# A change to a kernel

A Trainium2 kernel in raw Bass. Each change is traced through the code before it is run; then its result is given, and at the end why.

## The inputs

From the reference program:

~~~python
D_MODEL = 1024
BATCH = 1
SEQ = 256
DEPTH = 1
SC_WIDTH = D_MODEL // 4
SC_GROUPS = 4
SC_KERNEL = 3
SB_HEAD_DIM = 64
SB_HEADS = (D_MODEL // 4) // SB_HEAD_DIM
SB_WIDTH = SB_HEADS * SB_HEAD_DIM
SB_BLOCK = 128
SSM_INNER = D_MODEL // 2
SSM_HEAD_DIM = 64
SSM_HEADS = SSM_INNER // SSM_HEAD_DIM
SSM_GROUPS = 2
SSM_STATE = 64
SSM_CONV = 4
SSM_CHUNK = 256
SSM_CONV_DIM = SSM_INNER + 2 * SSM_GROUPS * SSM_STATE
N_BRANCH = 3
FFN_HIDDEN = -(-8 * D_MODEL // (3 * 256)) * 256
NORM_EPS = 1e-6
N_MOD = 6
PROJ_SIZES = (SC_WIDTH, SC_WIDTH, SC_WIDTH,
              SB_WIDTH, SB_WIDTH, SB_WIDTH,
              SSM_INNER, SSM_CONV_DIM, SSM_HEADS,
              D_MODEL, D_MODEL, D_MODEL)
IN_PROJ = sum(PROJ_SIZES)
MIX_WIDTH = D_MODEL
ATTN_WIDTH = MIX_WIDTH // 2
POOL_WIDTH = MIX_WIDTH - ATTN_WIDTH
N_HEADS = 8
HEAD_DIM = ATTN_WIDTH // N_HEADS
DILATED_BRANCHES = ((128, 1), (512, 4), (2048, 16))
MAX_SPAN = 2048
Q_BLOCK = 128
POOL_WINDOWS = (2, 4, 8, 16)
def setup_inputs(seed=0):
    out = dict(first_inputs(seed))
    for name, value in second_inputs(seed + 1).items():
        if name != "x":
            out[name + "_2"] = value
    return out
def setup_inputs(seed=0):
    import zlib
    import numpy as np
    out = dict(_drawn_inputs(seed))
    spreads = {}
    factors = {'ssm_conv_b': 8.0,
     'ssm_d': 6.394,
     'ssm_norm_w': 4.662,
     'b_ada_2': 5.412,
     'norm1_g_2': 5.341,
     'pool_scale_2': 3.599,
     'norm2_g_2': 3.697}
    for name, (base, spread) in spreads.items():
        noise = np.random.default_rng([zlib.crc32(name.encode()), seed]).standard_normal(out[name].shape)
        drawn = base * np.exp(spread * noise) if base else spread * noise
        out[name] = __import__('jax').numpy.asarray(drawn.astype(out[name].dtype))
    for name, factor in factors.items():
        out[name] = (out[name] * factor).astype(out[name].dtype)
    return out
~~~

## The kernel

This version passes the check below. Parts that the changes do not touch are left out, as marked.

~~~python
from contextlib import ExitStack
import numpy as np
import concourse.bass as bass
from concourse import mybir
ALU = mybir.AluOpType
ACT = mybir.ActivationFunctionType
F32 = mybir.dt.float32
F32R = mybir.dt.float32r
U32 = mybir.dt.uint32
X = mybir.AxisListType.X
P = 128
D = 1024
T = 256
NT = T // P
KC = D // P
UNIT = 2048
# ... lines 17 to 32 left out
    ORDER += [("gu", 2 * _i), ("dn", _i - 1), ("gu", 2 * _i + 1)]
ORDER += [("dn", PAIRS - 1)]
ORDER += [("qk2", j) for j in range(4)] + [("v2", 0), ("v2", 1), ("u2", 0), ("u2", 1)]
ORDER += [("wo2", j) for j in (1, 3, 0, 2)] + [("wq", j) for j in range(8)]
AT = {name: n for n, name in enumerate(ORDER)}
UNITS = len(ORDER)
SPLIT0 = AT["gu", 0]
SPLITS = AT["wo2", 1] - SPLIT0
# ... lines 41 to 46 stand in the diff
SMALL = {}
_at = 0
for _name, _n in (("c", 8), ("c2", 8), ("mod_b", 96), ("g_pre_mix", 8), ("g_pre_ffn", 8), ("g_post_mix", 8),
                  ("g_post_ffn", 8), ("norm1", 8), ("norm2", 8), ("ssm_b", 6), ("ssm_w", 24), ("sc_w", 6),
                  ("ssm_norm", 4), ("pool_scale", 4), ("ssm_d", 4), ("dt_b", 8), ("a_log", 8), ("w_dt", 64),
                  ("ident", P), ("tri", P), ("ones", P), ("suffix", P),
                  ("pool_w", 512), ("keys", 256), ("sb_keep", 384), ("sb_bias", 384), ("ssm_bias", 384),
                  ("dist", 384), ("count", 384),
# ... lines 55 to 58 left out
def build(nc, stream, mod_w, small, x, band, final_g, experts, out):
    with ExitStack() as ctx:
        start = {}
        def sb(name, n, dt=F32):
            start[name] = nc.sbuf_base
            return ctx.enter_context(nc.sbuf_tensor(name, [P, n], dt))
        def sem(name):
            return ctx.enter_context(nc.semaphore(name))
# ... lines 67 to 69 left out
        def cut(t, at, *dims):
            n = int(np.prod(dims))
            v = t[:, at:at + n]
            if len(dims) == 2:
                return v.rearrange("p (a b) -> p a b", a=dims[0])
            if len(dims) == 3:
                return v.rearrange("p (a b c) -> p a b c", a=dims[0], b=dims[1])
            return v
# ... lines 78 to 84 stand in the diff
        x_sb = sb("x_sb", NT * D)[:, :].rearrange("p (t d) -> p t d", t=NT)
        xn = sb("xn", NT * D)[:, :].rearrange("p (t d) -> p t d", t=NT)
        hT = sb("hT", KC * T)[:, :].rearrange("p (k t) -> p k t", k=KC)
        mT_flat = sb("mT", KC * T)
        mT = mT_flat[:, :].rearrange("p (k t) -> p k t", k=KC)
        diag = sb("diag", D)
        gate_row = sb("gate_row", D)
        scale_row = areaB[:, 6144:7168]
        shift_row = areaB[:, 7168:8192]
        modT = sb("modT", 96)
        cols = sb("cols", 64)
        stat = sb("stat", 64)
        dtb = sb("dtb", 192)
# ... lines 98 to 103 left out
        slot = [cut(ring, s * UNIT, UNIT) for s in range(RING)]
        gates = cut(gate_area, 0, 24, T)
        row = ([cut(gate_area, r * UNIT, UNIT) for r in range(3)] + [cut(mod_ring, r * UNIT, UNIT) for r in range(2)]
               + [cut(areaB, r * UNIT, UNIT) for r in range(4)] + [cut(ring, r * UNIT, UNIT) for r in range(3)])
        def mod_place(m):
            if 2 <= m < 5:
                return cut(gate_area, (m - 2) * UNIT, UNIT)
            if 5 <= m < MOD_EARLY:
# ... lines 112 to 118 stand in the diff
            return mod_in[m % 2], 16 * ((m - MOD_EARLY) // 2 + 1)
        xbc_raw = cut(areaA, 0, 6, T + 3)
        xbc = cut(areaA, 1554, 6, T)
        sc = cut(areaA, 3090, 6, T)
        cx = cut(areaA, 4626, 2, T + 2)
        ya = cut(areaA, 5142, 2, T)
        qk = cut(areaA, 5654, 4, T)
        v1 = cut(areaA, 6678, NT, T)
# ... lines 127 to 139 left out
        w_hi = [rounded(f"w_hi{s}", "gate_area", s * UNIT, UNIT) for s in range(RING)]
        w_lo = [rounded(f"w_lo{s}", "areaB", s * UNIT, UNIT) for s in range(RING)]
        hT_h, hT_l = rounded("hT_h", "mT", 0, KC, T), rounded("hT_l", "hT", 0, KC, T)
# ... lines 143 to 157 left out
        spread_w = [cut(mod_sum, n * FEW * P, FEW, P) for n in range(2)]
# ... lines 159 to 167 left out
        idx = sb("idx", NT * SLOTS, U32)
        gate_buf, now_buf, act_buf = sb("gate_buf", 2 * NT * TOPK), sb("now", 4 * FEW), sb("act", 4 * FEW)
# ... lines 170 to 177 left out
        c_silu = sem("c_silu")
# ... lines 179 to 204 left out
        pool_mm, pool_ev, pool_out, pool_y = sem("pool_mm"), sem("pool_ev"), sem("pool_out"), sem("pool_y")
        s_mm, s_ready = sem("s_mm"), sem("s_ready")
        top_v, top_exp, idx_ready = sem("top_v"), sem("top_exp"), sem("idx_ready")
        row_in = [sem(f"row_in{r}") for r in range(ROWS)]
        rows_open, xn_scaled, row_used, dot_done, gelu_done, spread_ready, weigh_step, y_done, pool_go = (
            sem("rows_open"), sem("xn_scaled"), sem("row_used"), sem("dot_done"), sem("gelu_done"),
            sem("spread_ready"), sem("weigh_step"), sem("y_done"), sem("pool_go"))
        out_ready, out_done = sem("out_ready"), sem("out_done")
        mod_in = [sem("mod_in0"), sem("mod_in1")]
        mod_early_in = [sem(f"mod_early_in{n}") for n in range(MOD_EARLY)]
        mod_summed, mod_used, mod_read = sem("mod_summed"), sem("mod_used"), sem("mod_read")
        mod_step = sem("mod_step")
        route_step = sem("route_step")
        acs_col_mm, acs_read = sem("acs_col_mm"), sem("acs_read")
        class Steps:
            def __init__(self, eng, s):
                self.eng, self.s, self.n = eng, s, 0
            def __call__(self, ins):
                ins.then_inc(self.s, 1)
                self.n += 1
            def wait(self, back=0):
                self.eng.wait_ge(self.s, self.n - back)
        block = ctx.enter_context(nc.Block())
        @block.sync
        def _(sp):
            n_c, n_late = SMALL["c2"][1], SMALL["pool_w"][0]
            sp.dma_start(sm[:, 0:n_c], small[:, 0:n_c]).then_inc(c_in, 16)
            for m in range(MOD_EARLY):
                sp.dma_start(mod_place(m), mod_w[m]).then_inc(mod_arrived(m)[0], 16)
# ... lines 234 to 240 left out
            def load(i, s, split):
# ... lines 242 to 246 left out
                sp.dma_start(slot[s], stream[bass.ds(RING * i + s, 1)].rearrange("o p n -> p (o n)"))\
                    .then_inc(w_in[s], 16)
            edge, edge2 = (SPLIT0 + RING) // RING, (SPLIT0 + SPLITS + RING) // RING
            with sp.Fori(1, edge) as i:
# ... lines 251 to 254 left out
            with sp.Fori(edge + 1, edge2) as i:
# ... lines 256 to 258 left out
            with sp.Fori(edge2, UNITS // RING) as i:
# ... lines 260 to 266 left out
        def _(pe):
# ... lines 268 to 272 left out
            def mod_sum_over_partitions(m, columns=None):
                for b in range(2):
                    o = columns[b] if columns else ps[:, BM, 2 * m + b:2 * m + b + 1]
                    at = T * sum_place(m) + b * P
                    last = mm(o, mod_sum[:, at:at + P], c_("ones", 0, 1),
                              start=True, stop=True)
                last.then_inc(mod_used, 1)
            def mod_units(*ms):
                for m in ms:
                    pe.wait_ge(mod_summed, m + 1)
                    if m in MOD_READS:
                        pe.wait_ge(mod_read, MOD_READS.index(m) + 1)
                    mod_sum_over_partitions(m)
            def gemm_T(w, bank, rhs, new=None):
                for b in range(2):
                    for k in range(KC):
                        if new is not None and b == 0:
                            hT_chunk(new, k)
                        at = (b * KC + k) * P
                        last = mm(ps[:, bank, b * T:(b + 1) * T], w[:, at:at + P], rhs[:, k, :],
                                  start=(k == 0), stop=(k == KC - 1))
# ... lines 294 to 304 left out
            def gemm3_T(w, bank, new=None):
                for b in range(2):
                    for k in range(KC):
                        if new is not None and b == 0:
                            hT_chunk(new, k)
                        at = (b * KC + k) * P
                        last = mm3(ps[:, bank, b * T:(b + 1) * T], [v[:, at:at + P] for v in w],
                                   [v[:, k, :] for v in hT_parts], k == 0, k == KC - 1)
# ... lines 313 to 323 left out
            def transposes(n):
                for t in range(NT):
                    pe.wait_ge(xn_ready, NT * n + t + 1)
                    for k in range(KC):
# ... lines 328 to 346 left out
            def wide(kind, j, lhs, late_first=False):
                w = arrived(kind, j)
                bank = B3 + 2 * (j // 2)
                for t in range(NT):
                    for k in range(4):
                        kk = 4 * (j % 2) + k
                        last = mm(ps[:, bank + t, :], lhs[:, kk, t * P:(t + 1) * P], w[:, 512 * k:512 * k + 512],
                                  start=(kk == (4 if late_first else 0)), stop=(kk == (3 if late_first else KC - 1)),
# ... lines 355 to 357 left out
            mod_units(0, 1)
            transposes(0)
            mod_units(*range(2, 8))
            for j in range(3):
                proj_T("xbc", j)
            for t in range(NT):
                for k in range(KC):
                    last = mm(ps[:, BX, 8 * t:8 * t + 8], hT[:, k, t * P:(t + 1) * P],
                              c_("w_dt", 8 * k, 8 * k + 8), start=(k == 0), stop=(k == KC - 1))
# ... lines 367 to 373 left out
            for t in range(NT):
                for k in range(KC):
                    last = mm(ps[:, bank, t * T:(t + 1) * T], hT[:, k, t * P:(t + 1) * P], w[:, k * T:(k + 1) * T],
                              start=(k == 0), stop=(k == KC - 1))
            last.then_inc(unit_done, 1)
            def sb_scores(h, part, stop):
                r = slice(64 * (h % 2), 64 * (h % 2) + 64)
                q, k = qk[r, h // 2, :], qk[r, 2 + h // 2, :]
# ... lines 382 to 388 stand in the diff
                last = sb_scores(h, 1, True)
# ... lines 390 to 400 stand in the diff
                        sb_scores(h, 0, False)
                        mm(ps[:, B3 + h, P:T], c_("ones"), sbl[:, h, T:T + P], start=False, stop=False)
                        mm(ps[:, B3 + h, 0:T], c_("suffix"), sbl[:, h, 0:T], start=False, stop=True)
                        sb_scores(h, 1, False)
                        last = mm(ps[:, B3 + h, T:T + P], c_("suffix"), sbl[:, h, T:T + P], start=False, stop=True)
                    last.then_inc(sb_sum, 1)
                if j == 4:
                    for t in range(NT):
# ... lines 409 to 422 left out
                if j == 6:
# ... lines 424 to 430 left out
                        last = mm(o[:, P:T], v1[:, 1, 64 * h:64 * h + 64], sba[:, h, T:T + P], start=False, stop=True,
                                  skip_group_check=True)
                    last.then_inc(sb_out, 1)
                    pe.wait_ge(a_ready, 2)
                    lo = SMALL["tri"][0]
                    for h in range(8):
                        o = ps[:, B3 + h // 2, (h % 2) * T:(h % 2) * T + T]
                        mm(o, a_rep[:, h, :], sm[:, lo:lo + T], start=True, stop=True)
# ... lines 439 to 445 stand in the diff
                        r = slice(64 * g, 64 * g + 64)
                        mm(ps[:, B3 + g, 0:T], xbc[r, 4, 0:P], xbc[r, 5, :], start=True, stop=True)
                        last = mm(ps[:, B3 + g, T:T + P], xbc[r, 4, P:T], xbc[r, 5, P:T], start=True, stop=True)
                    last.then_inc(bc_mm, 1)
                if j == 8:
                    pe.wait_ge(w_ready, 16)
                    for h in range(8):
                        r = slice(64 * (h % 2), 64 * (h % 2) + 64)
                        b = h // 2
                        o = ps[r, B3 + 2 + b // 2, (b % 2) * T:(b % 2) * T + T]
                        mm(o, x_tok[:, 0, 64 * h:64 * h + 64], decay[:, h, 0:T], start=True, stop=True)
# ... lines 457 to 463 stand in the diff
                    for g in range(2):
                        for b in range(2):
# ... lines 466 to 472 stand in the diff
            pe.wait_ge(yc_ready, 1)
            for j in range(4):
                if j == 1:
                    pe.wait_ge(row_ready, 2)
                if j >= 2:
                    pe.wait_ge(merged, j - 1)
                w = arrived("br", j)
                banks = (3, 4, 5) if j % 2 == 0 else (6, 7, 0)
                at = 0
                for n, (y, kc) in enumerate(((ya, 2), (yb, 2), (yc, 4))):
                    for b in range(2):
                        for k in range(kc):
                            last = mm(ps[:, banks[n], b * T:(b + 1) * T], w[:, at:at + P], y[:, k, :],
                                      start=(k == 0), stop=(k == kc - 1))
                            at += P
                last.then_inc(unit_done, 1)
# ... lines 489 to 496 stand in the diff
            def down(w, first, final):
                for f in range(2):
                    for t in range(NT):
                        for n in range(2):
                            cols_f = slice(f * D + 512 * n, f * D + 512 * n + 512)
                            last = mm3(ps[:, B3 + 2 * n + t, :],
                                       [v[:, f, t * P:(t + 1) * P] for v in (hid_h, hid_l)],
                                       [v[:, cols_f] for v in w], first and f == 0, final and f == 1,
                                       skip_group_check=True)
                last.then_inc(unit_done, 1)
            gate_up(0, 0)
# ... lines 508 to 518 stand in the diff
                    pe.wait_ge(lo_dve, 3 * i + (u0 - SPLIT0 + 1 - 6))
                    pe.wait_ge(lo_pool, 3 * i + (u0 - SPLIT0 + 1 - 6))
                    return w_hi[u0 % RING], w_lo[u0 % RING]
                w = parts_of(0)
                pe.wait_ge(hid_ready, 2 * i - 1)
                gemm3_T(w, 0).then_inc(unit_done, 1)
                for n in range(2):
                    pe.wait_ge(mod_summed, 2 * i + (25 + n))
                    mod_sum_over_partitions(n, [ps[:, BM, bass.ds(4 * i + (48 + 2 * n + b), 1)] for b in range(2)])
# ... lines 528 to 531 left out
            mod_units(46, 47)
# ... lines 533 to 543 left out
            def token_major(kind, bank):
                for j in range(2):
                    w = parts(kind, j)
                    for t in range(NT):
                        for k in range(4):
                            kk = 4 * j + k
                            last = mm3(ps[:, bank + t, :], [v[:, kk, t * P:(t + 1) * P] for v in hT_parts],
                                       [v[:, 512 * k:512 * k + 512] for v in w], kk == 0, kk == KC - 1)
# ... lines 552 to 660 left out
        def _(act):
            step = Steps(act, act_step)
# ... lines 663 to 675 left out
            def hT_part(n):
                for k in (0, 1, 4, 5):
                    act.wait_ge(x_T, KC // 2 * n + k // 2 + 1)
                    src = ps[:, B3 + k // 2, (k % 2) * T:(k % 2) * T + T]
                    act.wait_ge(col_ready, (1, 3, 4, 8)[n])
                    scale, bias = (cols[:, c + k:c + k + 1] for c in (16 * n, 16 * n + 8))
# ... lines 682 to 698 left out
            A(cols[:, 48:64], c_("c", 0, 16), ACT.Silu).then_inc(c_silu, 1)
# ... lines 700 to 724 left out
            step.wait()
            step(A(sbl, sbl, ACT.Exp, scale=-1.0))
            step.wait()
# ... lines 728 to 770 left out
            with act.Fori(1, PAIRS) as i:
# ... lines 772 to 859 left out
                gelu(g)
                if g % GROUPS == 5 and g // GROUPS < HEADS - 1:
                    gate_exp(g // GROUPS + 1)
                if g == HEADS * GROUPS - 2:
                    last_square(0)
            last_square(1)
            for t in range(NT):
                act.wait_ge(mean_sq, 7 + t)
                A(stat[:, 44 + t:45 + t], stat[:, 60 + t:61 + t], ACT.Sqrt).then_inc(root, 1)
        @block.gpsimd
        def _(pool):
            def load_mods(m0, m1):
                with pool.Fori(m0 // 2, m1 // 2) as i:
                    for n in range(2):
                        pool.wait_ge(mod_summed, 2 * i + (n - 1))
                        pool.sem_inc(pool_go, 1)
# ... lines 876 to 882 stand in the diff
                pool.dma_start(cut(mod_ring, (m % 2) * UNIT, UNIT),
                               mod_w[bass.ds(i * 2 + m, 1)].rearrange("o p n -> p (o n)")).then_inc(mod_in[m % 2], 16)
            def split_lo(u, i=0):
                s = u % RING
                pool.wait_ge(hi_ready, i * RING + (u - SPLIT0 + 1))
                nc.gpsimd.tensor_tensor(w_lo[s][:, HALF:], slot[s][:, HALF:], w_hi[s][:, HALF:].bitcast(F32),
                                        ALU.subtract).then_inc(lo_pool, 1)
            def hT_split(n):
                for m, k in enumerate((0, 1, 4, 5)):
# ... lines 892 to 909 stand in the diff
                load_mod(29, i)
                split_lo(SPLIT0 + 6 - 3, i)
                split_lo(SPLIT0 + 7 - 3, i)
            pool.dma_start(cut(areaA, 4096, 2048), band).then_inc(band_in, 16)
            for u in range(AT["dn", PAIRS - 1], AT["qk2", 2]):
                split_lo(u)
            hT_split(2)
            for u in range(AT["qk2", 2], SPLIT0 + SPLITS):
# ... lines 918 to 921 left out
            for n in range(HEADS * NT * TOPK):
# ... lines 923 to 930 left out
                pool.indirect_dma_start(row[n % ROWS], None, experts,
                                        bass.IndirectOffsetOnAxis(ap=idx[:, n:n + 1], axis=0))\
                    .then_inc(row_in[n % ROWS], 16)
        @block.vector
        def _(dve):
            V = nc.vector
            step = Steps(dve, dve_step)
            def rstd(n, pieces):
# ... lines 939 to 941 left out
                if pieces == 2:
                    step(V.tensor_tensor(stat[:, 8 * (n % 4) + 4:8 * (n % 4) + 6], src,
                                         stat[:, 8 * (n % 4) + 2:8 * (n % 4) + 4], ALU.add))
                    step.wait()
                    src = stat[:, 8 * (n % 4) + 4:8 * (n % 4) + 6]
                V.tensor_scalar(stat[:, 48 + 2 * (n % 8):50 + 2 * (n % 8)], src, 1.0 / D, EPS, ALU.mult, ALU.add)\
# ... lines 948 to 951 left out
                step.wait()
# ... lines 953 to 956 left out
            def hT_part(n):
                dve.wait_ge(col_ready, (1, 3, 4, 8)[n])
                for k in (2, 3, 6, 7):
                    dve.wait_ge(x_T, KC // 2 * n + k // 2 + 1)
                    src = ps[:, B3 + k // 2, (k % 2) * T:(k % 2) * T + T]
                    scale, bias = (cols[:, c + k:c + k + 1] for c in (16 * n, 16 * n + 8))
                    ins = V.tensor_scalar(hT[:, k, :], src, scale, bias, ALU.mult, ALU.add)
                    if n in (1, 2):
                        step(ins)
                        step(V.tensor_scalar(hT_h[:, k, :], src, scale, bias, ALU.mult, ALU.add))
                        step.wait()
                        ins = V.tensor_tensor(hT_l[:, k, :], hT[:, k, :], hT_h[:, k, :].bitcast(F32), ALU.subtract)
                    ins.then_inc(hT_dve, 1)
            def mod_products(places, first, vec, wait_for):
                o = [mod_sum[:, n * T:(n + 1) * T] for n in (first, first + 1)]
                for k in range(KC):
                    for n in range(2):
                        w = places[n].rearrange("p (k c) -> p k c", k=KC)[:, k, :]
                        if k == 0:
                            ins = V.tensor_scalar(o[n], w, vec[:, k:k + 1], None, ALU.mult)
                        else:
                            wait_for(1 if k < KC - 1 or n == 0 else 0)
                            ins = V.scalar_tensor_tensor(out=o[n], in0=w, scalar=vec[:, k:k + 1], in1=o[n],
                                                         op0=ALU.mult, op1=ALU.add)
                        if k < KC - 1:
                            yield ins
                        else:
                            ins.then_inc(mod_summed, 1)
            def split_lo(u, i=0):
                s = u % RING
                dve.wait_ge(hi_ready, i * RING + (u - SPLIT0 + 1))
                V.tensor_tensor(w_lo[s][:, 0:HALF], slot[s][:, 0:HALF], w_hi[s][:, 0:HALF].bitcast(F32),
                                ALU.subtract).then_inc(lo_dve, 1)
            def mod_units(m0, m1):
                for m in range(m0, m1, 2):
# ... lines 992 to 998 stand in the diff
                    for ins in mod_products([mod_place(m), mod_place(m + 1)], sum_place(m), vec, step.wait):
                        step(ins)
            def modulation(m0, m1):
                dve.wait_ge(mod_used, m1)
                V.tensor_tensor(modT[:, 2 * m0:2 * m1], ps[:, BM, 2 * m0:2 * m1], c_("mod_b", 2 * m0, 2 * m1),
                                ALU.add).then_inc(mod_read, 1)
                dve.wait_ge(mod_read, MOD_READS.index(m1) + 1)
            ident8 = c_("ident").unsqueeze(1).to_broadcast([P, 8, P])
            diag3 = diag[:, :].rearrange("p (k n) -> p k n", k=8)
            def spread(n, vec):
                if n:
                    dve.wait_ge(row_mm, 2 * n)
                V.tensor_tensor(diag3, ident8, vec.unsqueeze(2).to_broadcast([P, 8, P]), ALU.mult)\
                    .then_inc(diag_ready, 1)
            def residual(n, r, rows):
                dve.wait_ge(row_ready, rows)
                for t in range(NT):
# ... lines 1016 to 1023 left out
                    step.wait()
                    V.tensor_tensor(x_sb[:, t, :], x_sb[:, t, :], xn[:, t, :], ALU.add).then_inc(res_done, 1)
            step(V.memset(xbc_raw[:, :, 0:3], 0.0))
            step(V.memset(cx[:, :, 0:2], 0.0))
            mod_units(0, 2)
            normalise(0, rstd(0, 1))
            mod_units(2, 8)
            dve.wait_ge(small_in, 16)
            modulation(0, 8)
            step(V.scalar_tensor_tensor(out=cols[:, 0:8], in0=modT[:, 8:16], scalar=1.0, in1=c_("g_pre_mix"),
                                        op0=ALU.add, op1=ALU.mult))
            step.wait()
            V.tensor_copy(cols[:, 8:16], modT[:, 0:8]).then_inc(col_ready, 1)
            dve.wait_ge(col_ready, 1)
            hT_part(0)
            for k in range(4):
                for b in range(6):
# ... lines 1041 to 1045 left out
                    else:
                        step.wait(5)
                        ins = V.scalar_tensor_tensor(out=xbc[:, b, :], in0=xbc_raw[:, b, k:k + T], scalar=w,
                                                     in1=xbc[:, b, :], op0=ALU.mult, op1=ALU.add)
                        if k < 3:
                            step(ins)
                        else:
                            ins.then_inc(conv_done, 1)
                if k == 2:
                    step.wait()
            dt, a, ea = dtb[:, 0:16], dtb[:, 16:32], dtb[:, 32:40]
            mag, e, u, l, lin = dtb[:, 48:64], dtb[:, 64:80], dtb[:, 80:96], dtb[:, 96:112], dtb[:, 112:128]
            dve.wait_ge(dt_mm, 1)
            step(V.tensor_tensor(lin.rearrange("p (t h) -> p t h", t=NT),
                                 ps[:, BX, 0:16].rearrange("p (t h) -> p t h", t=NT),
                                 c_("dt_b").unsqueeze(1).to_broadcast([P, NT, 8]), ALU.add))
            step.wait()
# ... lines 1063 to 1068 stand in the diff
            step(V.scalar_tensor_tensor(out=dtb[:, 128:144], in0=u, scalar=-1.0, in1=e, op0=ALU.add,
                                        op1=ALU.subtract))
            step(V.reciprocal(dtb[:, 144:160], u))
            step.wait()
            step(V.scalar_tensor_tensor(out=dtb[:, 160:176], in0=dtb[:, 128:144], scalar=-1.0, in1=dtb[:, 144:160],
                                        op0=ALU.mult, op1=ALU.mult))
            dve.wait_ge(dt_log, 1)
            dve.wait_ge(dt_lin, 2)
            step(V.tensor_tensor(lin, lin, l, ALU.add))
            step.wait()
            step(V.tensor_tensor(dt, lin, dtb[:, 160:176], ALU.add))
            step.wait()
# ... lines 1081 to 1089 left out
            step.wait()
            for k in range(3):
                for b in range(2):
                    w = c_("sc_w", 3 * b + k, 3 * b + k + 1)
                    if k == 0:
                        step(V.tensor_scalar(ya[:, b, :], cx[:, b, 0:T], w, None, ALU.mult))
                    else:
                        step.wait(1)
                        step(V.scalar_tensor_tensor(out=ya[:, b, :], in0=cx[:, b, k:k + T], scalar=w,
# ... lines 1099 to 1105 stand in the diff
                step(V.scalar_tensor_tensor(out=sbl[:, h, :], in0=ps[:, B3 + h, 0:384], scalar=0.0,
                                            in1=sbl[:, h, :], op0=ALU.max, op1=ALU.add))
            step.wait()
# ... lines 1109 to 1121 stand in the diff
                col = ps[:, B3 + h // 2, (h % 2) * T:(h % 2) * T + T]
                V.scalar_tensor_tensor(out=decay[:, h, 0:T], in0=col, scalar=dtb[:, 176 + h:177 + h],
                                       in1=c_("ssm_bias", 0, T), op0=ALU.subtract, op1=ALU.add).then_inc(dec_arg, 1)
                V.scalar_tensor_tensor(out=decay[:, h, T:384], in0=col[:, P:T], scalar=dtb[:, 184 + h:185 + h],
                                       in1=c_("ssm_bias", T, 384), op0=ALU.subtract, op1=ALU.add)\
                    .then_inc(dec_arg, 1)
            dve.wait_ge(bc_mm, 1)
            for h in range(8):
                if h % 4 == 0:
                    dve.wait_ge(dec_exp, h // 4 + 1)
                for t, (lo, hi) in enumerate(((0, T), (T, 384))):
# ... lines 1133 to 1139 stand in the diff
                                            in1=ps[:, B3 + 2 + b // 2, (b % 2) * T:(b % 2) * T + T],
                                            op0=ALU.mult, op1=ALU.add))
            step.wait()
# ... lines 1143 to 1149 stand in the diff
            dve.wait_ge(yroot, 1)
            step(V.reciprocal(ysq[:, 0:2, :], ysq[:, 0:2, :]))
            step.wait()
            for b in range(4):
                ins = V.scalar_tensor_tensor(out=yc[:, b, :], in0=yc[:, b, :], scalar=c_("ssm_norm", b, b + 1),
                                             in1=ysq[:, b // 2, :], op0=ALU.mult, op1=ALU.mult)
                if b < 3:
                    step(ins)
            step.wait()
            ins.then_inc(yc_ready, 1)
            modulation(8, 20)
            step(V.tensor_tensor(modT[:, 16:24], modT[:, 16:24], c_("g_post_mix"), ALU.mult))
            step.wait()
            spread(0, modT[:, 16:24])
# ... lines 1164 to 1169 stand in the diff
                    dve.wait_ge(evac, 23)
                banks = (3, 4, 5) if j % 2 == 0 else (6, 7, 0)
                pr = prod[3 * (j % 2):3 * (j % 2) + 3]
                for n in range(3):
                    step(V.tensor_tensor(pr[n], ps[:, banks[n], :].rearrange("p (b t) -> p b t", b=2),
                                         gates[:, 8 * n + 2 * j:8 * n + 2 * j + 2, :], ALU.mult))
                step.wait()
# ... lines 1177 to 1183 stand in the diff
            dve.wait_ge(res_done, 2)
            normalise(1, rstd(2, 1))
            hT_part(1)
            def hidden(f, i=0):
                dve.wait_ge(silu_done, i * 2 + (f + 1))
                up = ps[:, f, T:2 * T]
                V.tensor_tensor(hid[:, f, :], sg[:, f, :], up, ALU.mult).then_inc(hid_step, 1)
                V.tensor_tensor(hid_h[:, f, :], sg[:, f, :], up, ALU.mult).then_inc(hid_step, 1)
                dve.wait_ge(hid_step, i * 4 + (2 * f + 2))
                V.tensor_tensor(hid_l[:, f, :], hid[:, f, :], hid_h[:, f, :].bitcast(F32), ALU.subtract)\
# ... lines 1194 to 1204 stand in the diff
                hidden(0, i)
                dve.wait_ge(mod_used, 2 * i + 26)
# ... lines 1207 to 1213 stand in the diff
                hidden(1, i)
                split_lo(SPLIT0 + 6 - 3, i)
                split_lo(SPLIT0 + 7 - 3, i)
            modulation(20, 48)
            step(V.tensor_tensor(modT[:, 40:48], modT[:, 40:48], c_("g_post_ffn"), ALU.mult))
            step(V.scalar_tensor_tensor(out=cols[:, 32:40], in0=modT[:, 56:64], scalar=1.0, in1=c_("norm1"),
                                        op0=ALU.add, op1=ALU.mult))
            step.wait()
            V.tensor_copy(cols[:, 40:48], modT[:, 48:56]).then_inc(col_ready, 1)
# ... lines 1223 to 1230 left out
            V.scalar_tensor_tensor(out=modT[:, 80:88], in0=modT[:, 80:88], scalar=1.0, in1=c_("norm2"),
                                   op0=ALU.add, op1=ALU.mult).then_inc(col_ready, 2)
            dve.wait_ge(col_ready, 6)
            V.tensor_copy(cols[:, 48:56], modT[:, 80:88]).then_inc(col_ready, 1)
            V.tensor_copy(cols[:, 56:64], modT[:, 72:80]).then_inc(col_ready, 1)
            for b in range(2):
# ... lines 1237 to 1239 left out
                for n in range(4):
                    slope = 2.0 ** (-(4 * b + n + 1))
                    ins = V.scalar_tensor_tensor(out=pexp[:, n, :], in0=c_("dist"), scalar=-8.0 * slope,
                                                 in1=ps[:, B3 + n, 0:384], op0=ALU.mult, op1=ALU.add)
                    if n < 3:
                        step(ins)
                ins.then_inc(at_read, 1)
                step.wait()
# ... lines 1248 to 1251 left out
                step.wait()
# ... lines 1253 to 1257 left out
                step.wait()
                for t, (lo, hi) in enumerate(((0, P), (P, 384))):
                    step(V.tensor_reduce(stat[:, 16 + 4 * t:20 + 4 * t], pnrm[:, :, lo:hi], X, ALU.add))
                step.wait()
                step(V.reciprocal(stat[:, 16:24], stat[:, 16:24]))
                step.wait()
                for t, (lo, hi) in enumerate(((0, P), (P, 384))):
                    ins = V.tensor_tensor(pnrm[:, :, lo:hi], pnrm[:, :, lo:hi],
                                          stat[:, 16 + 4 * t:20 + 4 * t].unsqueeze(2).to_broadcast([P, 4, hi - lo]),
                                          ALU.mult)
                    if t == 0:
                        step(ins)
                step.wait()
                ins.then_inc(at_p, 1)
# ... lines 1272 to 1281 left out
            def own(ins):
                ins.then_inc(route_step, 1)
# ... lines 1284 to 1302 left out
            def route_keys(h, t):
# ... lines 1304 to 1310 left out
                own(V.tensor_tensor(cand[:, t, :].rearrange("p (i j) -> p i j", i=TOPK),
                                    sv[:, 2 * t, :].unsqueeze(2).to_broadcast([P, TOPK, TOPK]),
                                    sv[:, 2 * t + 1, :].unsqueeze(1).to_broadcast([P, TOPK, TOPK]), ALU.add))
                settled()
            def route_pairs(h, t):
# ... lines 1316 to 1333 left out
                for p in range(2):
                    own(V.tensor_reduce(pick[p][:, part], onehot[p][:, part, :], X, ALU.add))
                settled()
                at = NT * TOPK * h + TOPK * t
                V.scalar_tensor_tensor(out=idx[:, at:at + TOPK], in0=pick[0][:, part], scalar=float(P),
                                       in1=pick[1][:, part], op0=ALU.mult, op1=ALU.add).then_inc(idx_ready, 1)
# ... lines 1340 to 1342 left out
            def gates_of(h):
                z = stat[:, 0:NT]
                dve.wait_ge(top_exp, h + 1)
                V.tensor_reduce(z, gate_h[h % 2], X, ALU.add).then_inc(weigh_step, 1)
# ... lines 1347 to 1352 left out
            def dot_products(g):
                t = g % GROUPS // (GROUPS // NT)
                for r in range(FEW):
# ... lines 1356 to 1358 left out
                    V.tensor_tensor_reduce(u, u, xn[:, t, :], 1.0, 0.0, ALU.mult, ALU.add,
# ... lines 1360 to 1369 left out
            def last_residual(t):
# ... lines 1371 to 1373 left out
                step.wait()
                V.tensor_tensor(x_sb[:, t, :], x_sb[:, t, :], y_tmp, ALU.add).then_inc(res_done, 1)
                dve.wait_ge(res_done, 7 + t)
            dve.sem_inc(rows_open, 1)
# ... lines 1378 to 1382 left out
            dve.wait_ge(x_T, 4 * KC // 2)
            for y, op in ((scale_row, ALU.mult), (shift_row, ALU.add)):
                for t in range(NT):
                    step(V.tensor_tensor(xn[:, t, :], xn[:, t, :], y, op))
                step.wait()
            dve.sem_inc(xn_scaled, 1)
# ... lines 1389 to 1407 left out
            def last_norm(t):
                dve.wait_ge(sq_sum, 17 + t)
                V.tensor_scalar(stat[:, 60 + t:61 + t], stat[:, 16 + t:17 + t], 1.0 / D, EPS, ALU.mult, ALU.add)\
# ... lines 1411 to 1414 left out
                step.wait()
# ... lines 1416 to 1423 left out
def _t_units(w):
    w = w.reshape(KC, P, -1, 2, P).transpose(2, 1, 3, 0, 4)
    return w.reshape(w.shape[0], P, UNIT)
def _m_units(w):
    n = w.shape[1] // 512
    return w.reshape(2, 4, P, n, 512).transpose(3, 0, 2, 1, 4).reshape(2 * n, P, UNIT)
def _pair_blocks(w):
    k = w.shape[0] // P
    return w.reshape(k, P, KC // 2, 2, P).transpose(2, 1, 3, 0, 4).reshape(KC // 2, P, -1)
def _mod_units(w):
    return w.reshape(KC, P, -1, T).transpose(2, 1, 0, 3).reshape(-1, P, UNIT)
# ... lines 1435 to 1455 left out
def kernel(**inputs):
# ... lines 1457 to 1459 left out
    for name in ("mod_w", "mod_b", "g_pre_mix", "g_post_mix", "g_pre_ffn", "g_post_ffn", "w_in", "sc_conv_w",
# ... lines 1461 to 1469 left out
    gu = f["w_ffn_in"].reshape(KC, P, 2, FB, P).transpose(3, 1, 2, 0, 4).reshape(FB, P, UNIT)
    w2 = f["w_in_2"]
    kinds = {
        "xbc": _t_units(part["xbc"]), "sc": _t_units(part["sc"]),
        "qk": np.concatenate([_t_units(part["q"]), _t_units(part["k"])]),
        "v": part["v"].reshape(KC, P, T).transpose(1, 0, 2).reshape(1, P, UNIT),
# ... lines 1476 to 1478 left out
        "dn": f["w_ffn_out"].reshape(PAIRS, 2, P, D).transpose(0, 2, 1, 3).reshape(PAIRS, P, UNIT),
# ... lines 1480 to 1485 left out
    pieces = {
# ... lines 1487 to 1496 left out
        "w_dt": part["dt"].reshape(KC, P, 8).transpose(1, 0, 2).reshape(P, 64),
# ... lines 1498 to 1502 left out
    arrays = {
        "stream": stream, "mod_w": np.concatenate([_mod_units(f["mod_w"]), _mod_units(f["w_ada_2"])]),
# ... lines 1505 to 1516 left out
~~~

## The check

Each version is built for the chip and then run in the instruction-level simulator with its race detector on. The run must end, and the outputs must be finite and agree with the reference within bounds. A version can fail by a data race, a semaphore race, a deadlock, NaN or inf, wrong values, a read of memory that it has not written, or a refusal by the build. The simulator fills memory that was never written with NaN and refuses most reads of bytes that still belong to an earlier tile.

## Change 1, to the kernel above

~~~diff
--- before.py
+++ after.py
@@ -41,6 +41,7 @@
 HALF = 3 * UNIT // 4
 MODS = 48
 MOD_EARLY = 8
+MOD_FRONT = 28
 MOD_READS = [8, 20, 48]
 def DONE(kind, j):
     return AT[kind, j] + 1
@@ -78,7 +79,7 @@
         ring = sb("ring", RING * UNIT)
         mod_ring = sb("mod_ring", 2 * UNIT)
         gate_area = sb("gate_area", 24 * T)
-        mod_sum = sb("mod_sum", 4 * T)
+        mod_sum = sb("mod_sum", 8 * T)
         areaA = sb("areaA", 8216)
         areaB = sb("areaB", 9728)
         sm = sb("small", SMALL_N)
@@ -112,7 +113,9 @@
                 return cut(areaB, (m - 5) * UNIT, UNIT)
             return cut(mod_ring, (m % 2) * UNIT, UNIT)
         def sum_place(m):
-            return m % 4 if m < 24 else m % 2
+            if m < MOD_EARLY:
+                return m % 4
+            return m % 8 if m < MOD_FRONT else m % 2
         def mod_arrived(m):
             if m < MOD_EARLY:
                 return mod_early_in[m], 16
@@ -382,7 +385,6 @@
                 if part == 0:
                     return mm(ps[:, B3 + h, 0:T], k[:, 0:P], q[:, :], start=True, stop=stop)
                 return mm(ps[:, B3 + h, T:T + P], k[:, P:T], q[:, P:T], start=True, stop=stop)
-            mod_units(8, 9)
             pe.wait_ge(evac, 8)
             for h in range(4):
                 sb_scores(h, 0, True)
@@ -390,11 +392,10 @@
             last.then_inc(sb_z, 1)
             for j in range(2):
                 proj_T("z", j)
-            mod_units(10, 11)
             for j in range(12):
                 proj_T("gl", j)
                 if j == 3:
-                    mod_units(12, 13)
+                    mod_units(*range(8, 12))
                 if j == 2:
                     pe.wait_ge(sb_lk, 1)
                     for h in range(4):
@@ -439,7 +440,7 @@
                         last = mm(o[:, P:T], a_rep[:, 8 + h, :], c_("tri"), start=False, stop=True,
                                   skip_group_check=True)
                     last.then_inc(acs_mm, 1)
-                    mod_units(14, 15)
+                    mod_units(*range(12, 16))
                 if j == 7:
                     pe.wait_ge(dec_arg, 16)
                     for g in range(2):
@@ -457,7 +458,6 @@
                         last = mm(o[:, P:T], x_tok[:, 1, 64 * h:64 * h + 64], decay[:, h, T:T + P], start=False, stop=True,
                                   skip_group_check=True)
                     last.then_inc(y_mm, 1)
-                    mod_units(16, 17)
                 if j == 9:
                     pe.wait_ge(ysq_ready, 1)
                     pe.wait_ge(sb_y, 1)
@@ -466,7 +466,7 @@
                             last = mm(ps[:, BX, g * T:(g + 1) * T], c_("ones"), ysq[:, 2 * g + b, :], start=(b == 0),
                                       stop=(b == 1))
                     last.then_inc(ysum_mm, 1)
-                    mod_units(18, 19)
+            mod_units(*range(16, 20))
             pe.wait_ge(yms, 1)
             broadcast_row(0)
             pe.wait_ge(ya_ready, 1)
@@ -489,8 +489,7 @@
             pe.wait_ge(merged, 4)
             for j in range(4):
                 wide("wo", j, mT)
-                if j in (0, 2):
-                    mod_units(20 + j, 21 + j)
+            mod_units(*range(20, MOD_FRONT))
             transposes(1)
             def gate_up(j, bank):
                 gemm3_T(parts("gu", j), bank, 1 if j == 0 else None).then_inc(unit_done, 1)
@@ -508,11 +507,9 @@
             gate_up(1, 1)
             pe.wait_ge(hid_ready, 1)
             gate_up(2, 0)
-            mod_units(24, 25)
             pe.wait_ge(hid_ready, 2)
             down(parts("dn", 0), True, False)
             gate_up(3, 1)
-            mod_units(26, 27)
             with pe.Fori(2, PAIRS) as i:
                 def parts_of(n):
                     u0 = AT["gu", 4] + n
@@ -876,7 +873,7 @@
                         pool.dma_start(cut(mod_ring, n * UNIT, UNIT),
                                        mod_w[bass.ds(2 * i + n, 1)].rearrange("o p n -> p (o n)"))\
                             .then_inc(mod_in[n], 16)
-            load_mods(MOD_EARLY, 24)
+            load_mods(MOD_EARLY, MOD_FRONT + 2)
             def load_mod(m, i=0):
                 pool.wait_ge(mod_summed, i * 2 + (m - 1))
                 pool.sem_inc(pool_go, 1)
@@ -892,18 +889,12 @@
                     pool.wait_ge(hTh_act, 4 * (n - 1) + m + 1)
                     nc.gpsimd.tensor_tensor(hT_l[:, k, :], hT[:, k, :], hT_h[:, k, :].bitcast(F32),
                                             ALU.subtract).then_inc(hT_lo, 1)
-            load_mod(24)
-            load_mod(25)
             split_lo(SPLIT0)
             split_lo(SPLIT0 + 1)
             hT_split(1)
             split_lo(SPLIT0 + 2)
-            load_mod(26)
-            load_mod(27)
             split_lo(SPLIT0 + 3)
             split_lo(SPLIT0 + 4)
-            load_mod(28)
-            load_mod(29)
             with pool.Fori(1, PAIRS - 1) as i:
                 split_lo(SPLIT0 + 5 - 3, i)
                 load_mod(28, i)
@@ -992,7 +983,7 @@
                     if m == 0:
                         dve.wait_ge(c_silu, 1)
                     elif m >= 4:
-                        dve.wait_ge(mod_used, m - 2 if m < 24 else m)
+                        dve.wait_ge(mod_used, m - 2 if m < MOD_EARLY else max(MOD_EARLY, m - 6))
                     for n in range(2):
                         dve.wait_ge(*mod_arrived(m + n))
                     vec = cols[:, 48 + 8 * (m // 24):56 + 8 * (m // 24)]
@@ -1063,6 +1054,7 @@
             V.scalar_tensor_tensor(out=mag, in0=lin, scalar=-1.0, in1=lin, op0=ALU.mult, op1=ALU.max)\
                 .then_inc(dt_lin, 1)
             V.tensor_scalar(lin, lin, 0.0, None, ALU.max).then_inc(dt_lin, 1)
+            mod_units(8, 10)
             dve.wait_ge(dt_exp, 1)
             V.tensor_scalar(u, e, 1.0, None, ALU.add).then_inc(dt_one, 1)
             dve.wait_ge(dt_one, 1)
@@ -1099,7 +1091,7 @@
                                                     in1=ya[:, b, :], op0=ALU.mult, op1=ALU.add))
             step.wait()
             V.tensor_tensor(ya, ya, sc[:, 0:2, :], ALU.mult).then_inc(ya_ready, 1)
-            mod_units(8, 12)
+            mod_units(10, 12)
             z4 = ps[:, B3:B3 + 4, 0:384]
             dve.wait_ge(sb_log, 1)
             for h in range(4):
@@ -1109,13 +1101,14 @@
             dve.wait_ge(late_in, 16)
             V.tensor_tensor(sbl, sbl, c_("sb_keep").unsqueeze(1).to_broadcast([P, 4, 384]), ALU.mult)\
                 .then_inc(sb_lk, 1)
-            mod_units(12, 14)
+            mod_units(12, 16)
             dve.wait_ge(sb_sum, 1)
             V.tensor_tensor(sba, z4, c_("sb_bias").unsqueeze(1).to_broadcast([P, 4, 384]), ALU.add)\
                 .then_inc(sb_arg, 1)
+            mod_units(16, 20)
             dve.wait_ge(acs_col_mm, 1)
             V.tensor_copy(dtb[:, 176:192], ps[:, BX, 0:16]).then_inc(acs_read, 1)
-            mod_units(14, 16)
+            mod_units(20, 22)
             dve.wait_ge(acs_mm, 1)
             dve.wait_ge(acs_read, 1)
             for h in range(8):
@@ -1133,7 +1126,7 @@
                     V.scalar_tensor_tensor(out=decay[:, h, lo:hi], in0=decay[:, h, lo:hi],
                                            scalar=dt[:, 8 * t + h:8 * t + h + 1], in1=ps[:, B3 + h // 4, lo:hi],
                                            op0=ALU.mult, op1=ALU.mult).then_inc(w_ready, 1)
-            mod_units(16, 18)
+            mod_units(22, 24)
             dve.wait_ge(y_mm, 1)
             for b in range(4):
                 step(V.scalar_tensor_tensor(out=yc[:, b, :], in0=xbc[:, b, :], scalar=c_("ssm_d", b, b + 1),
@@ -1143,7 +1136,6 @@
             step(V.tensor_tensor(yc, yc, zg, ALU.mult))
             step.wait()
             V.tensor_tensor(ysq, yc, yc, ALU.mult).then_inc(ysq_ready, 1)
-            mod_units(18, 20)
             dve.wait_ge(ysum_mm, 1)
             V.tensor_scalar(ysq[:, 0:2, :], ps[:, BX, :].rearrange("p (b t) -> p b t", b=2), 1.0 / (2 * P), EPS, ALU.mult,
                             ALU.add).then_inc(yms, 1)
@@ -1164,6 +1156,7 @@
             step(V.scalar_tensor_tensor(out=cols[:, 16:24], in0=modT[:, 32:40], scalar=1.0, in1=c_("g_pre_ffn"),
                                         op0=ALU.add, op1=ALU.mult))
             V.tensor_copy(cols[:, 24:32], modT[:, 24:32]).then_inc(col_ready, 2)
+            mod_units(24, MOD_FRONT)
             for j in range(4):
                 dve.wait_ge(unit_done, DONE("br", j))
                 if j == 0:
@@ -1177,7 +1170,6 @@
                 step(V.tensor_tensor(pr[0], pr[0], pr[1], ALU.add))
                 step.wait()
                 V.tensor_tensor(mT[:, 2 * j:2 * j + 2, :], pr[0], pr[2], ALU.add).then_inc(merged, 1)
-            mod_units(20, 24)
             split_lo(SPLIT0)
             split_lo(SPLIT0 + 1)
             residual(0, rstd(1, 2), 2)
@@ -1194,11 +1186,9 @@
                     .then_inc(hid_ready, 1)
             split_lo(SPLIT0 + 2)
             hidden(0)
-            mod_units(24, 26)
             hidden(1)
             split_lo(SPLIT0 + 3)
             split_lo(SPLIT0 + 4)
-            mod_units(26, 28)
             with dve.Fori(1, PAIRS) as i:
                 split_lo(SPLIT0 + 5 - 3, i)
                 dve.wait_ge(unit_done, 3 * i + (AT["dn", 0] - 3 + 1))
@@ -1207,7 +1197,7 @@
                 for n in range(2):
                     dve.wait_ge(mod_in[n], 16 * i + (mod_arrived(26)[1]))
                 own = [0]
-                for ins in mod_products([mod_place(26), mod_place(27)], sum_place(26), cols[:, 56:64],
+                for ins in mod_products([mod_place(26), mod_place(27)], sum_place(MOD_FRONT), cols[:, 56:64],
                                         lambda n: dve.wait_ge(mod_step, 14 * i + (own[0] - n - 14))):
                     ins.then_inc(mod_step, 1)
                     own[0] += 1
~~~

### Trace

1. The hunks in order.
 - `MOD_FRONT = 28` is new.
 - `mod_sum` grows from 4*T to 8*T floats.
 - `sum_place` becomes m%4 below 8, m%8 for 8..27, and m%2 from 28.
 - PE: units 8..11 move to gl j=3, 12..15 to the end of j=6, 16..19 after the gl loop, 20..27 after `wo`. The calls for 24..27 in the FFN prologue go. All write bank BM and wait on `mod_summed`.
 - Pool: `load_mods` now covers units 8..29, and the six single `load_mod` calls go. Touches `mod_ring`, `mod_in`, `pool_go`.
 - DVE: the `mod_used` wait becomes max(8, m-6). The pairs 8..27 move earlier, the last before the `br` loop. The rolled loop takes `sum_place(MOD_FRONT)`.

2. Do the new slots of `mod_sum` get reused too soon? Units 4..7 use places 0..3.
 - m=8 waits `mod_used` 8, so places 0,1 are free, and 2,3 are free for m=10 as well.
 - m=12 and 14 use places 4..7, not used before.
 - m=16 waits 10 (units 8,9 read), 18 waits 12, 20 waits 14, 22 waits 16, 24 waits 18, 26 waits 20. Each is exactly the previous tenant of that place plus one.
 The top place ends at 8*256 = 2048 floats, the allocated width. PE reads `T * sum_place(m) + b * P`, through the same function, after `mod_summed` m+1.

3. Does the rolled loop agree with itself? DVE writes from `sum_place(28)` = 0, so places 0 and 1. PE calls `mod_sum_over_partitions(n, ...)` with n = 0,1, and `sum_place` gives 0 and 1. At i=1 DVE waits `mod_used` 28, so the front is fully read. PE at i=2 waits `mod_summed` 29 and 30, the sums of units 28 and 29. A middle trip, DVE i=5, waits 36 and sums units 36,37. The last trip, i=10 with PAIRS = 11 (48 units), sums 46,47, and `mod_units(46, 47)` takes them.

4. Pool counts. `Fori(4, 15)` loads m = 2i+n, waiting `mod_summed` m-1: m=8 waits 7, m=9 waits 8, m=29 waits 28. From m=10 on the previous tenant of a ring slot is m-2, whose sum is counted by m-1. On `mod_in[0]` units 8,10,...,28 make 11 arrivals, 176. DVE at i=1 waits 16 + `mod_arrived(26)[1]` = 16 + 160 = 176. The loop's `load_mod(28, 1)` fetches unit 30 after `mod_summed` 29. A slot's next DMA starts only after its predecessor was consumed, so no two in-flight DMAs share a semaphore; that matters because the Trainium skill's page on DMA says in-flight DMAs sharing one can satisfy a wait early.

5. Can DVE and PE now wait on each other? Follow DVE.
 - Units 8,9 in the dt code and 10,11 after `ya_ready` need only `mod_used` 8, reached before PE's `proj_T("xbc", j)`. ACT is delayed at `dt_one`, not blocked.
 - `sb_lk` comes after that; PE needs it at j=2, before units 8..11 at j=3. There `mod_summed` 12 is already met.
 - 12..15 need only 8. `sb_sum` comes from j=2. Then `sb_arg` is given, and 16..19 need 10 and 12, both given at j=3.
 - `acs_read` is given, and then units 20,21 wait `mod_used` 14, which PE raises only at the end of j=6.

6. Is that last wait a cycle? PE must pass j=4..6 first. It uses `a_ready` and the sb attention results; DVE's part of the latter, `sb_arg`, is already given. Every DVE line between `sb_lk` and `acs_mm` is printed, and none increments `a_ready`, so its source is not a DVE line after this block and before `acs_mm`. The next DVE signal after the sums of units 20,21, `dec_arg`, depends on `acs_mm`, which precedes the new PE units 12..15 in j=6; nothing PE needs by then can depend on it. PE then finds `mod_summed` 16 met, since DVE has summed 20. The wait closes.

7. Onwards.
 - Units 22,23 need 16, given in j=6.
 - `y_mm` and `ysum_mm` (j=8, j=9) have no modulation wait in front.
 - After the gl loop PE does 16..19 with `mod_summed` 20 met, before `wait_ge(yms, 1)` and before `broadcast_row(0)`. So `modulation(8, 20)` gets its 20, and only then is `spread(0, ...)` due.
 - 24..27 need 18 and 20, given. The `br` loop then runs, and PE's 20..27 after `wo` find `mod_summed` 28 met.
 No cycle.

8. Bank BM: can PE write while DVE reads? The PSUM page makes concurrent access to one bank and quadrant an error. `m in MOD_READS` still triggers for 8 (waits `mod_read` 1) and for 20 (waits 2), each first in its new range. `modulation(20, 48)` waits for 48, the last write. Every modulation matmul is a one-instruction group in its own column, so clearing the bank's bits loses no sum. Nothing else in the moved places has an open group in BM.

9. Do removed waits leave something else unordered? Previously Pool reached `split_lo(SPLIT0)` only after `mod_summed` 24, which came after the `br` merges; now it arrives with 28, before them. Pool writes `w_lo` in areaB, where DVE's products may lie. The remaining gate is `hi_ready` 1. The producer of `w_hi` writes gate_area, floats 0..2047 for slot 0, which hold gates 0..7; another slot would hold gates 8..15 or 16..23. DVE reads `gates[8n+2j...]` through j=3, so a correct writer of `w_hi` must already follow `merged` 4, in either version, since it never took its order from Pool. The writer's wait itself is left out. `merged` 4 also completes the reads of `pr`, and `unit_done` of `br` covers PE's y operands.

10. Later slots: `split_lo(SPLIT0 + 3)` on Pool lost the waits of `load_mod(26)` and `load_mod(27)`. It rewrites a `w_lo` slot PE read for gu 0. `hi_ready` 4 follows an overwrite of the matching `w_hi`, read by the same PE unit. The rolled loop's split uses `hi_ready` alone too.

11. PE's dropped waits: (8,9) before `sb_scores` ordered it after DVE. The score banks were last read by `hT_part(0)`, completed through the hT waits of the projections; `sb_lk` at j=2 orders everything later. In `wo`, `merged` 4 frees banks 3..6. `gate_up(2, 0)` and `gate_up(3, 1)` still follow `hid_ready` 1 and 2. DVE's `step` chains around the insertions: `dt_lin`, `dt_one` and `mod_summed` carry their own waits, and `mod_products` waits through the same `step.wait`. The vec for 24..27 stays `cols[:, 56:64]`, overwritten much later.

12. Space: 1024 more floats are 4 KiB per partition. The visible buffers come to about 50,700 floats, near 198 KiB, against about 208 KiB usable. Some constants behind the sizes are left out, so the exact total cannot be formed.

13. No fault was found. The riskiest new access is Pool's `w_lo` write into areaB, closed by `pool.wait_ge(hi_ready, ...)`; the tightest new wait is `mod_used` 14 before `acs_mm`, closed by units 12..15 in j=6. A small doubt remains over space and unseen lines. The forecast is a pass.

Verdict before the run: it passes the check (chance of passing: 83 in 100).

### Result

The version passed the check. It also gave the right result on a Trainium2 chip.

## Why change 1 passed

A near version was refused by the build:

~~~text
ValueError: I-3427: Engine Pool is invalid for TensorScalarPtr instruction. Must be DVE. A scalar_tensor_tensor runs only on the Vector engine (DVE), and the compiler refuses the program. Use nc.vector.scalar_tensor_tensor
  line 1510, in kernel: build(nc, *args, out)
  line 866, in build: @block.gpsimd
  line 903, in _: mod_product(m)
  line 894, in mod_product: ins = G.scalar_tensor_tensor(out=o, in0=w[:, k, :], scalar=vec[:, k:k + 1], in1=o,
~~~

From that version to this one (the hunks that bear on the fault; 5 others are left out):

~~~diff
--- before.py
+++ after.py
@@ -441,4 +441,5 @@
                                   skip_group_check=True)
                     last.then_inc(acs_mm, 1)
+                    mod_units(*range(12, 16))
                 if j == 7:
                     pe.wait_ge(dec_arg, 16)
@@ -458,5 +459,4 @@
                                   skip_group_check=True)
                     last.then_inc(y_mm, 1)
-                    mod_units(*range(12, 16))
                 if j == 9:
                     pe.wait_ge(ysq_ready, 1)
@@ -866,4 +866,13 @@
         @block.gpsimd
         def _(pool):
+            def load_mods(m0, m1):
+                with pool.Fori(m0 // 2, m1 // 2) as i:
+                    for n in range(2):
+                        pool.wait_ge(mod_summed, 2 * i + (n - 1))
+                        pool.sem_inc(pool_go, 1)
+                        pool.dma_start(cut(mod_ring, n * UNIT, UNIT),
+                                       mod_w[bass.ds(2 * i + n, 1)].rearrange("o p n -> p (o n)"))\
+                            .then_inc(mod_in[n], 16)
+            load_mods(MOD_EARLY, MOD_FRONT + 2)
             def load_mod(m, i=0):
                 pool.wait_ge(mod_summed, i * 2 + (m - 1))
@@ -881,26 +890,4 @@
                     nc.gpsimd.tensor_tensor(hT_l[:, k, :], hT[:, k, :], hT_h[:, k, :].bitcast(F32),
                                             ALU.subtract).then_inc(hT_lo, 1)
-            G = nc.gpsimd
-            p_step = Steps(pool, pool_step)
-            def mod_product(m):
-                o = mod_sum[:, T * sum_place(m):T * sum_place(m) + T]
-                w = mod_place(m).rearrange("p (k c) -> p k c", k=KC)
-                vec = cols[:, 48 + 8 * (m // 24):56 + 8 * (m // 24)]
-                pool.wait_ge(*mod_arrived(m))
-                pool.wait_ge(mod_used, m - 3 if m < 12 else m - 7)
-                p_step(G.tensor_scalar(o, w[:, 0, :], vec[:, 0:1], None, ALU.mult))
-                for k in range(1, KC):
-                    p_step.wait()
-                    ins = G.scalar_tensor_tensor(out=o, in0=w[:, k, :], scalar=vec[:, k:k + 1], in1=o,
-                                                 op0=ALU.mult, op1=ALU.add)
-                    if k < KC - 1:
-                        p_step(ins)
-                ins.then_inc(mod_summed, 1)
-            pool.wait_ge(c_silu, 1)
-            load_mod(MOD_EARLY)
-            load_mod(MOD_EARLY + 1)
-            for m in range(MOD_EARLY, MOD_POOL):
-                mod_product(m)
-                load_mod(m + 2)
             split_lo(SPLIT0)
             split_lo(SPLIT0 + 1)
@@ -997,5 +984,5 @@
                         dve.wait_ge(c_silu, 1)
                     elif m >= 4:
-                        dve.wait_ge(mod_used, m - 2)
+                        dve.wait_ge(mod_used, m - 2 if m < MOD_EARLY else max(MOD_EARLY, m - 6))
                     for n in range(2):
                         dve.wait_ge(*mod_arrived(m + n))
@@ -1068,4 +1055,5 @@
                 .then_inc(dt_lin, 1)
             V.tensor_scalar(lin, lin, 0.0, None, ALU.max).then_inc(dt_lin, 1)
+            mod_units(8, 10)
             dve.wait_ge(dt_exp, 1)
             V.tensor_scalar(u, e, 1.0, None, ALU.add).then_inc(dt_one, 1)
@@ -1104,4 +1092,5 @@
             step.wait()
             V.tensor_tensor(ya, ya, sc[:, 0:2, :], ALU.mult).then_inc(ya_ready, 1)
+            mod_units(10, 12)
             z4 = ps[:, B3:B3 + 4, 0:384]
             dve.wait_ge(sb_log, 1)
@@ -1113,9 +1102,12 @@
             V.tensor_tensor(sbl, sbl, c_("sb_keep").unsqueeze(1).to_broadcast([P, 4, 384]), ALU.mult)\
                 .then_inc(sb_lk, 1)
+            mod_units(12, 16)
             dve.wait_ge(sb_sum, 1)
             V.tensor_tensor(sba, z4, c_("sb_bias").unsqueeze(1).to_broadcast([P, 4, 384]), ALU.add)\
                 .then_inc(sb_arg, 1)
+            mod_units(16, 20)
             dve.wait_ge(acs_col_mm, 1)
             V.tensor_copy(dtb[:, 176:192], ps[:, BX, 0:16]).then_inc(acs_read, 1)
+            mod_units(20, 22)
             dve.wait_ge(acs_mm, 1)
             dve.wait_ge(acs_read, 1)
@@ -1135,4 +1127,5 @@
                                            scalar=dt[:, 8 * t + h:8 * t + h + 1], in1=ps[:, B3 + h // 4, lo:hi],
                                            op0=ALU.mult, op1=ALU.mult).then_inc(w_ready, 1)
+            mod_units(22, 24)
             dve.wait_ge(y_mm, 1)
             for b in range(4):
@@ -1164,4 +1157,5 @@
                                         op0=ALU.add, op1=ALU.mult))
             V.tensor_copy(cols[:, 24:32], modT[:, 24:32]).then_inc(col_ready, 2)
+            mod_units(24, MOD_FRONT)
             for j in range(4):
                 dve.wait_ge(unit_done, DONE("br", j))
~~~

The easiest break is the wait of units 20 and 21: `mod_units(20, 22)` waits `mod_used` for max(8, 14) = 14 and stands in front of DVE's `acs_mm` wait. PE reaches 14 because `mod_units(*range(12, 16))` follows `last.then_inc(acs_mm, 1)` in j = 6, and its `mod_summed` need of 16 is already met: DVE has summed 20. The same wait guards slot reuse: m = 16 waits 10, after units 8 and 9 left places 0 and 1.

The near version put the products of units 8 up to `MOD_POOL` on Pool with `G.scalar_tensor_tensor`; the value of `MOD_POOL` is not printed, but the DVE calls added here cover units 8 to 27. The build refused that line: "Must be DVE". The rule deciding that refusal comes from the message. This version deletes `mod_product` and gets the same sums from `mod_products`, whose `V.scalar_tensor_tensor` runs on DVE, through the added `mod_units` calls. Pool's printed compute is `tensor_tensor` subtraction, beside DMA issue.

The near version also kept PE's units 12..15 after `y_mm` and `mod_used, m - 2` on DVE. Its refusal shows nothing about those; that arrangement was not run.

The trace in hindsight. Steps 2, 5 and 6 decided it: the places recount as free at 10, 12, 14, 16, 18 and 20, and `mod_used` 14 is reached in j = 6. One detail of step 1 is false: not all "pairs 8..27 move earlier" on DVE, since units 10 and 11 stay after `ya_ready` and units 12 and 13 stay after `sb_lk`; steps 5 and 6 use the right places. The near version's hazard, the engine allowed for the multiply-add, was not examined; the products stay on DVE here.

Step 6 infers the source of `a_ready`. Step 8 claims "Nothing else in the moved places has an open group in BM" with the bank constants left out. Steps 9 and 10 rest on the unseen writer of `w_hi`. The build and both passing runs settle the space doubt of step 12; for the unseen orderings, the simulator found no race and the chip run gave the right result.

To carry over. When modulation products move between engines, check first that each instruction is allowed on its new engine (`scalar_tensor_tensor` only on DVE), then that every slot-reuse wait is met by PE work needing no later DVE signal.
